# A change to a kernel

A Trainium2 kernel in Tile for eight cores. Each change is traced through the code before it is run; then its result is given, and at the end why.

## The inputs

From the reference program:

~~~python
D_MODEL = 1024
BATCH = 1
SEQ = 1024
DEPTH = 1
A_W = D_MODEL // 2
CONV_A = 31
B_W = D_MODEL // 2
CONV_B = 3
C_HEADS = 8
C_HEAD_DIM = 64
C_W = C_HEADS * C_HEAD_DIM
Q_BLOCK = 128
M_HEADS = 4
M_HEAD_DIM = 64
M_W = M_HEADS * M_HEAD_DIM
MEM_LEN = 256
N_BRANCH = 4
ALPHA = (2.0 * DEPTH) ** 0.25
BETA = (8.0 * DEPTH) ** -0.25
LN_EPS = 1e-5
SPLITS = (
    2 * A_W, A_W,
    B_W, B_W, B_W, B_W,
    C_W, C_W, C_W, C_HEADS, C_W,
    M_W, M_W,
    N_BRANCH * D_MODEL,
)
IN_COLS = sum(SPLITS)
SPLIT_CUTS = tuple(int(c) for c in np.cumsum(SPLITS)[:-1])
kernel_name = 'hybrid_gated_conformer_shortconv_fox_memxattn'
_drawn_inputs = setup_float32
def setup_float32(seed: int = 0) -> dict:
    key = jax.random.key(0)
    ks = jax.random.split(key, 20)
    f32 = jnp.float32
    nrm = lambda k, shape, scale: jax.random.normal(k, shape, f32) * scale
    return {
        'x': nrm(ks[0], (BATCH, SEQ, D_MODEL), 1.0),
        'mem': nrm(ks[1], (BATCH, MEM_LEN, D_MODEL), 1.0),
        'w_in': nrm(ks[2], (DEPTH, D_MODEL, IN_COLS), D_MODEL ** -0.5),
        'b_forget': jax.random.uniform(ks[3], (DEPTH, C_HEADS), f32, 1.0, 5.0),
        'conv_a_w': nrm(ks[4], (DEPTH, CONV_A, A_W), CONV_A ** -0.5),
        'conv_a_b': nrm(ks[5], (DEPTH, A_W), 0.02),
        'ln_a_g': 1.0 + nrm(ks[6], (DEPTH, A_W), 0.05),
        'ln_a_b': nrm(ks[7], (DEPTH, A_W), 0.02),
        'conv_b_w': nrm(ks[8], (DEPTH, CONV_B, B_W), CONV_B ** -0.5),
        'w_kv_mem': nrm(ks[9], (DEPTH, D_MODEL, 2 * M_W), D_MODEL ** -0.5),
        'mem_ln_g': 1.0 + nrm(ks[10], (D_MODEL,), 0.05),
        'mem_ln_b': nrm(ks[11], (D_MODEL,), 0.02),
        'p_a': nrm(ks[12], (DEPTH, A_W, D_MODEL), BETA * A_W ** -0.5),
        'p_b': nrm(ks[13], (DEPTH, B_W, D_MODEL), BETA * B_W ** -0.5),
        'p_c': nrm(ks[14], (DEPTH, C_W, D_MODEL), BETA * C_W ** -0.5),
        'p_m': nrm(ks[15], (DEPTH, M_W, D_MODEL), BETA * M_W ** -0.5),
        'w_out': nrm(ks[16], (DEPTH, D_MODEL, D_MODEL), BETA * D_MODEL ** -0.5),
        'ln_g': 1.0 + nrm(ks[17], (DEPTH, D_MODEL), 0.05),
        'ln_b': nrm(ks[18], (DEPTH, D_MODEL), 0.02),
    }
def setup_float32(seed=0):
    import zlib
    import numpy as np
    out = dict(_drawn_inputs(seed))
    spreads = {}
    factors = {'mem': 5.878,
     'b_forget': 188.16,
     'conv_a_b': 64.0,
     'ln_a_g': 200.0,
     'ln_a_b': 200.0,
     'w_kv_mem': 5.636,
     'mem_ln_g': 8.0,
     'mem_ln_b': 22.44,
     'p_m': 5.514,
     'ln_b': 2.909,
     'conv_a_w': 2.865,
     'conv_b_w': 8.0,
     'p_b': 8.0,
     'p_c': 64.0}
    for name, (base, spread) in spreads.items():
        noise = np.random.default_rng([zlib.crc32(name.encode()), seed]).standard_normal(out[name].shape)
        drawn = base * np.exp(spread * noise) if base else spread * noise
        out[name] = __import__('jax').numpy.asarray(drawn.astype(out[name].dtype))
    for name, factor in factors.items():
        out[name] = (out[name] * factor).astype(out[name].dtype)
    return out
def setup_inputs():
    return {k: jnp.asarray(v).astype(jnp.bfloat16) for k, v in setup_float32(0).items()}
~~~

## The kernel

This version passes the check below. Parts that the changes do not touch are left out, as marked.

~~~python
import concourse.bass as bass
from concourse import mybir
BF = mybir.dt.bfloat16
F32 = mybir.dt.float32
ALU = mybir.AluOpType
ACT = mybir.ActivationFunctionType
AX = mybir.AxisListType
ds = bass.ds
GROUPS = [list(range(8))]
ALPHA = 2.0 ** 0.25
EPS = 1e-5
O_AU, O_AV, O_AG = 0, 512, 1024
O_BH, O_BB, O_BC, O_BG = 1536, 2048, 2560, 3072
O_Q, O_K, O_V, O_F, O_CG = 3584, 4096, 4608, 5120, 5128
O_MQ, O_MG, O_G = 5640, 5896, 6152
def input_shard_spec():
    return {}
def kernel(tc, ins, outs):
    nc = tc.nc
    x = ins["x"][0]
    mem = ins["mem"][0]
    w_in = ins["w_in"][0].rearrange("(k p) c -> p k c", p=128)
    out = outs[0][0]
    cp = tc.sbuf_pool(name="const", bufs=1)
    rp = tc.sbuf_pool(name="roll", bufs=2)
    p1 = tc.psum_pool(name="p1", bufs=4)
    p2 = tc.psum_pool(name="p2", bufs=2)
    bp = tc.sbuf_pool(name="big", bufs=9)
    ORD = {mybir.EngineType.PE, mybir.EngineType.SP, mybir.EngineType.DVE, mybir.EngineType.Activation}
    with cp as cp, rp as rp, p1 as p1, p2 as p2, bp as bp, tc.manual_schedule(engines=ORD):
        T = lambda shape, dt, name: cp.tile(shape, dt, name=name)
        def big(shape):
            return bp.tile(shape, BF, name="wbig")
        def ps1(dt=F32):
# ... lines 35 to 97 stand in the diff
                                base=0, pattern=[[-1, 128]], channel_multiplier=1)
        maskn = T([128, 128], BF, "maskn")
        nc.gpsimd.memset(maskn[:], 0.0)
        nc.gpsimd.affine_select(out=maskn[:], in_=maskn[:], compare_op=ALU.is_ge, fill=-1e30,
                                base=0, pattern=[[-1, 128]], channel_multiplier=1)
        triu = T([128, 128], F32, "triu")
# ... lines 104 to 106 left out
        onesf = T([128, 128], F32, "onesf")
        nc.gpsimd.memset(onesf[:], 1.0)
        nhalf = T([128, 1], F32, "nhalf")
        nc.gpsimd.memset(nhalf[:], -0.5)
        onesb = T([128, 128], BF, "onesb")
        nc.gpsimd.memset(onesb[:], 1.0)
        rev32 = T([32, 32], BF, "rev32")
        nc.gpsimd.memset(rev32[:], 0.0)
        nc.gpsimd.affine_select(out=rev32[:], in_=rev32[:], compare_op=ALU.not_equal, fill=1.0,
                                base=-31, pattern=[[1, 32]], channel_multiplier=1)
        rev4 = T([4, 4], BF, "rev4")
# ... lines 118 to 129 stand in the diff
        nc.gpsimd.memset(rawb[:], 0.0)
        nc.gpsimd.dma_start(out=rawa[1:32, 0:64], in_=ins["conv_a_w"][0][:, ds(gc64, 64)])
        nc.gpsimd.dma_start(out=rawa[0:31, 64:128], in_=ins["conv_a_w"][0][:, ds(gc64, 64)])
        nc.gpsimd.dma_start(out=rawb[1:4, 0:64], in_=ins["conv_b_w"][0][:, ds(gc64, 64)])
        nc.gpsimd.dma_start(out=rawb[0:3, 64:128], in_=ins["conv_b_w"][0][:, ds(gc64, 64)])
        cab16 = T([128, 1], BF, "cab16")
        for h in range(2):
            nc.gpsimd.dma_start(
                out=cab16[64 * h:64 * h + 64, :],
                in_=ins["conv_a_b"][0, ds(gc64, 64)].rearrange("(c o) -> c o", o=1),
            )
        lag16 = T([128, 4], BF, "lag16")
# ... lines 142 to 159 stand in the diff
        def transpose8(dst, src):
            pt = ps1(BF)
            for k in range(8):
                nc.tensor.transpose(pt[:, k * 128:(k + 1) * 128], src[:, k * 128:(k + 1) * 128], ident[:])
            evac(dst, pt[:].rearrange("p (k r) -> p k r", k=8))
        def proj(w, h):
            ps = ps1()
            for k in range(8):
                nc.tensor.matmul(ps[:], lhsT=w[:, k, :], rhs=xT[:, k, h * 512:(h + 1) * 512],
                                 start=(k == 0), stop=(k == 7))
            return ps
        xT = T([128, 8, 1024], BF, "xT")
        qa = T([67, 1024], BF, "qa")
# ... lines 173 to 179 stand in the diff
            nc.scalar.mul(out=qa[0:64, sl], in_=ps[0:64, :], mul=0.125)
            nc.vector.tensor_copy(out=ka[0:64, sl], in_=ps[64:128, :])
        def f_vf(g):
            ps = ps1()
            for i4 in range(4):
                i = g * 4 + i4
                for k in range(8):
# ... lines 187 to 213 stand in the diff
            val = T([128, nl], BF, name + "v")
            nc.vector.tensor_scalar(out=val[:], in0=ps[:, 0:nl], scalar1=scale, scalar2=None, op0=ALU.mult)
            wt = T([128, nl, 64], BF, name)
            nc.gpsimd.tensor_tensor(
                out=wt[:],
                in0=val[:].unsqueeze(2).to_broadcast([128, nl, 64]),
                in1=e64[:].unsqueeze(1).to_broadcast([128, nl, 64]),
                op=ALU.mult,
            )
# ... lines 223 to 242 stand in the diff
            nc.scalar.activation(out=sg[:], in_=ps[64:128, :], func=ACT.Tanh, scale=0.5)
            for ph in range(2):
                nc.vector.scalar_tensor_tensor(
                    out=ha[64 * ph:64 * ph + 64, 16 + h * 256:16 + h * 256 + 256],
                    in0=sg[:].rearrange("p (t f) -> p t f", f=2)[:, :, ph],
                    scalar=1.0,
                    in1=ps[0:64, :].rearrange("p (t f) -> p t f", f=2)[:, :, ph],
                    op0=ALU.add, op1=ALU.mult)
        send_a = T([64, 8, 2, 128], BF, "send_a")
        send_b = T([64, 8, 2, 128], BF, "send_b")
        gc = T([64, 1024], BF, "gc")
        def f_cg(h):
            ps = proj(w_cg, h)
            th = rp.tile([128, 512], BF, name="th")
            nc.scalar.activation(out=th[:], in_=ps[:], func=ACT.Tanh, scale=0.5)
            nc.vector.scalar_tensor_tensor(out=gc[:, h * 512:(h + 1) * 512], in0=th[0:64, :], scalar=1.0,
                                           in1=ps[0:64, :], op0=ALU.add, op1=ALU.mult)
            nc.vector.scalar_tensor_tensor(
                out=send_a[:, h * 4:h * 4 + 4, 1, :],
                in0=th[64:128, :].rearrange("p (s r) -> p s r", r=128), scalar=1.0,
                in1=ps[64:128, :].rearrange("p (s r) -> p s r", r=128), op0=ALU.add, op1=ALU.mult)
        cva = {}
        def f_conva(part):
# ... lines 266 to 271 left out
            if part == 1:
                for ph in range(2):
                    nc.scalar.activation(
                        out=send_a[:, :, 0, :].rearrange("p s (t f) -> p s t f", f=2)[:, :, :, ph],
                        in_=psa[64 * ph:64 * ph + 64, :].rearrange("p (s t) -> p s t", s=8),
                        func=ACT.Identity, bias=cab[64 * ph:64 * ph + 64, :])
        recv_a = T([128, 4, 256], BF, "recv_a")
        recv_b = T([128, 4, 256], BF, "recv_b")
        def exchange(recv, send, stream):
            with tc.collective(replica_groups=GROUPS, shared_outs=[recv[:]], sems=1, stream=stream) as cc:
                inc = cc.remote_dma_broadcast_einops(
# ... lines 283 to 291 stand in the diff
            bcb = rp.tile([128, 512], BF, name="bcb")
            nc.scalar.copy(out=bcb[:], in_=pA[:])
            bst[h] = bcb
        def f_b2(h):
            bcb = bst[h]
            pB = proj(w_b2, h)
# ... lines 298 to 308 left out
        def f_convb():
            psb = ps1()
            for s in range(2):
                nc.tensor.matmul(psb[:], lhsT=wcb[:, 2 * s:2 * s + 2, :].rearrange("p f c -> p (f c)"),
                                 rhs=hb[:, 16 - s:16 - s + 512], start=(s == 0), stop=(s == 1))
            for ph in range(2):
                nc.vector.tensor_tensor(
# ... lines 316 to 341 stand in the diff
                nc.vector.bn_stats(out=st[:, h, :], in_=src[:, h * 512:(h + 1) * 512])
            nc.vector.bn_aggr(out=mv[:], in_=st[:])
# ... lines 344 to 378 stand in the diff
            for k in range(8):
# ... lines 380 to 391 stand in the diff
            n = (i + 1) * 128
            ps = ps2()
            for c0 in range(0, n, 512):
                c1 = min(n, c0 + 512)
                nc.tensor.matmul(ps[:, c0:c1], lhsT=qa[:, i * 128:(i + 1) * 128], rhs=ka[:, c0:c1],
                                 start=True, stop=(c1 < n))
            nc.tensor.matmul(ps[:, n - 128:n], lhsT=ident[:], rhs=maskn[:], start=False, stop=True)
            nm = rp.tile([128, 1], F32, name="nm", bufs=4)
# ... lines 400 to 406 left out
        def att_t(i):
            n = (i + 1) * 128
            pb = PB[i][0]
            pt = ps1(BF)
# ... lines 411 to 415 left out
        def att_v(i):
            pbt, rs = PT[i], PB[i][1]
            po = ps1()
# ... lines 419 to 422 left out
        def f_zc():
            pt = ps1(BF)
            for i in range(8):
                nc.tensor.transpose(pt[0:64, i * 128:(i + 1) * 128], oN[:, i, :], ident[:])
            nc.vector.tensor_tensor(out=send_b[:, :, 1, :], in0=pt[0:64, :].rearrange("p (s r) -> p s r", r=128),
                                    in1=gc[:].rearrange("p (s r) -> p s r", r=128), op=ALU.mult)
        gt = T([128, 4, 1024], BF, "gt")
        def f_g(i):
            n, h, w = w_g[i]
            ps = ps1()
# ... lines 433 to 590 stand in the diff
~~~

## The check

Each version is built for the chip and then run in the instruction-level simulator with its race detector on. The run must end, and the outputs must be finite and agree with the reference within bounds. A version can fail by a data race, a semaphore race, a deadlock, NaN or inf, wrong values, a read of memory that it has not written, or a refusal by the build. The simulator fills memory that was never written with NaN and refuses most reads of bytes that still belong to an earlier tile. Tile gives a tile its slot at its first write; tiles of one tag take their slots in the order in which the code first writes them, while other ready work may be reordered; a deadlock over slots is found when the kernel is built. The race detector takes semaphore waits and drains, with what follows from them, as order. Queue order serves between TensorE's matmuls and transposes, except in the row-tile case below; on another engine it does not order a compute instruction's write after an earlier compute instruction's read, whatever the distance. It also counts as data races, when nothing orders them, two engines on one PSUM bank and 32-partition quadrant, reads included; two matmuls from different row tiles of one tiling mode into one bank and quadrant; and two Pool instructions in which different Q7 cores both read or both write the same 16 partitions, the cores being counted from each operand's start partition. A wait on an engine's compute instruction covers its earlier compute instructions. Most reads of SBUF or PSUM bytes last written under another tensor's name are refused, padding included.

## Change 1, to the kernel above

~~~diff
--- before.py
+++ after.py
@@ -35,63 +35,6 @@
             return p1.tile([128, 512 if dt == F32 else 1024], dt, name="bank")
         def ps2():
             return p2.tile([128, 1024], F32, name="bank2")
-        xr = []
-        def load_x(lo, hi, srcap):
-            for i in range(lo, hi):
-                t = rp.tile([128, 1024], BF, name="xr", bufs=8)
-                nc.sync.dma_start(out=t[:], in_=srcap[i * 128:(i + 1) * 128, :])
-                xr.append(t)
-        def wpair(name, o1, o2):
-            t = T([128, 8, 128], BF, name)
-            nc.sync.dma_start(out=t[:, :, 0:64], in_=w_in[:, :, ds(c64 + o1, 64)])
-            nc.sync.dma_start(out=t[:, :, 64:128], in_=w_in[:, :, ds(c64 + o2, 64)])
-            return t
-        load_x(0, 4, x)
-        pid = nc.sync.partition_id()
-        c64 = pid * 64
-        w_qk = wpair("w_qk", O_Q, O_K)
-        w_vf = T([128, 8, 65], BF, "w_vf")
-        nc.sync.dma_start(out=w_vf[:, :, 0:64], in_=w_in[:, :, ds(c64 + O_V, 64)])
-        nc.sync.dma_start(out=w_vf[:, :, 64:65], in_=w_in[:, :, ds(pid + O_F, 1)])
-        load_x(4, 8, x)
-        w_a = wpair("w_a", O_AU, O_AV)
-        w_cg = wpair("w_cg", O_CG, O_AG)
-        w_b1 = wpair("w_b1", O_BC, O_BB)
-        w_b2 = wpair("w_b2", O_BH, O_BG)
-        xo = T([128, 1024], BF, "xo")
-        nc.sync.dma_start(out=xo[:], in_=x[ds(pid * 128, 128), :])
-        load_x(0, 2, mem)
-        memr = xr[8:]
-        w_kv = big([128, 8, 512])
-        nc.sync.dma_start(out=w_kv[:], in_=ins["w_kv_mem"][0].rearrange("(k p) c -> p k c", p=128))
-        mgb = T([128, 1024], BF, "mgb")
-        mbb = T([128, 1024], BF, "mbb")
-        nc.sync.dma_start(out=mgb[:], in_=ins["mem_ln_g"][:].unsqueeze(0).to_broadcast([128, 1024]))
-        nc.sync.dma_start(out=mbb[:], in_=ins["mem_ln_b"][:].unsqueeze(0).to_broadcast([128, 1024]))
-        w_m = big([128, 8, 512])
-        nc.sync.dma_start(out=w_m[:], in_=w_in[:, :, O_MQ:O_MQ + 512])
-        w_g = []
-        for n in (3, 1, 0, 2):
-            for h in range(2):
-                t = big([128, 8, 512])
-                o = O_G + n * 1024 + h * 512
-                nc.sync.dma_start(out=t[:], in_=w_in[:, :, o:o + 512])
-                w_g.append((n, h, t))
-        pw = {}
-        for nm, kt in (("p_m", 2), ("p_b", 4), ("p_a", 4), ("p_c", 4)):
-            pw[nm] = big([128, kt, 1024])
-            pat = "(k p) d -> p k d" if nm == "p_m" else "(p k) d -> p k d"
-            nc.sync.dma_start(out=pw[nm][:], in_=ins[nm][0].rearrange(pat, k=kt))
-        w_o = [big([128, 4, 1024]) for _ in range(2)]
-        for h in range(2):
-            nc.sync.dma_start(
-                out=w_o[h][:],
-                in_=ins["w_out"][0].rearrange("(k p) d -> p k d", p=128)[:, 4 * h:4 * h + 4, :],
-            )
-        lng = T([128, 1024], BF, "w_qk")
-        lnb = T([128, 1024], BF, "w_a")
-        nc.sync.dma_start(out=lng[:], in_=ins["ln_g"][0:1, :].to_broadcast([128, 1024]))
-        nc.sync.dma_start(out=lnb[:], in_=ins["ln_b"][0:1, :].to_broadcast([128, 1024]))
         ident = T([128, 128], BF, "ident")
         nc.gpsimd.memset(ident[:], 0.0)
         nc.gpsimd.affine_select(out=ident[:], in_=ident[:], compare_op=ALU.not_equal, fill=1.0,
@@ -118,12 +61,31 @@
         nc.gpsimd.memset(rev4[:], 0.0)
         nc.gpsimd.affine_select(out=rev4[:], in_=rev4[:], compare_op=ALU.not_equal, fill=1.0,
                                 base=-3, pattern=[[1, 4]], channel_multiplier=1)
+        xr = []
+        def load_x(i, srcap, eng):
+            t = rp.tile([128, 1024], BF, name="xr", bufs=8)
+            eng.dma_start(out=t[:], in_=srcap[i * 128:(i + 1) * 128, :])
+            xr.append(t)
+        def wpair(name, o1, o2):
+            t = T([128, 8, 128], BF, name)
+            nc.sync.dma_start(out=t[:, :, 0:64], in_=w_in[:, :, ds(c64 + o1, 64)])
+            nc.sync.dma_start(out=t[:, :, 64:128], in_=w_in[:, :, ds(c64 + o2, 64)])
+            return t
+        for i in range(4):
+            load_x(i, x, nc.scalar if i % 2 else nc.sync)
+        pid = nc.sync.partition_id()
+        c64 = pid * 64
+        apid = nc.scalar.partition_id()
         gpid = nc.gpsimd.partition_id()
         gc64 = gpid * 64
+        w_qk = wpair("w_qk", O_Q, O_K)
+        for i in range(4, 8):
+            load_x(i, x, nc.sync)
+        w_vf = T([128, 8, 65], BF, "w_vf")
+        nc.sync.dma_start(out=w_vf[:, :, 0:64], in_=w_in[:, :, ds(c64 + O_V, 64)])
+        nc.sync.dma_start(out=w_vf[:, :, 64:65], in_=w_in[:, :, ds(pid + O_F, 1)])
         bfg = T([128, 1], BF, "bfg")
-        nc.gpsimd.dma_start(
-            out=bfg[:], in_=ins["b_forget"][:, ds(gpid, 1)].to_broadcast([128, 1])
-        )
+        nc.scalar.dma_start(out=bfg[:], in_=ins["b_forget"][:, ds(apid, 1)].to_broadcast([128, 1]))
         rawa = T([32, 128], BF, "rawa")
         rawb = T([4, 128], BF, "rawb")
         nc.gpsimd.memset(rawa[:], 0.0)
@@ -142,18 +104,59 @@
         lab16 = T([128, 4], BF, "lab16")
         nc.gpsimd.dma_start(out=lag16[:], in_=ins["ln_a_g"][0].rearrange("(p k) -> p k", k=4))
         nc.gpsimd.dma_start(out=lab16[:], in_=ins["ln_a_b"][0].rearrange("(p k) -> p k", k=4))
+        w_a = wpair("w_a", O_AU, O_AV)
+        w_cg = wpair("w_cg", O_CG, O_AG)
+        load_x(0, mem, nc.sync)
+        load_x(1, mem, nc.sync)
+        memr = xr[8:]
+        xo = T([128, 1024], BF, "xo")
+        nc.sync.dma_start(out=xo[:], in_=x[ds(pid * 128, 128), :])
+        w_b1 = wpair("w_b1", O_BC, O_BB)
+        w_b2 = wpair("w_b2", O_BH, O_BG)
+        mgb = T([128, 1024], BF, "mgb")
+        mbb = T([128, 1024], BF, "mbb")
+        nc.sync.dma_start(out=mgb[:], in_=ins["mem_ln_g"][:].unsqueeze(0).to_broadcast([128, 1024]))
+        nc.sync.dma_start(out=mbb[:], in_=ins["mem_ln_b"][:].unsqueeze(0).to_broadcast([128, 1024]))
+        w_kv = T([128, 8, 64], BF, "w_kv")
+        nc.sync.dma_start(
+            out=w_kv[:], in_=ins["w_kv_mem"][0].rearrange("(k p) c -> p k c", p=128)[:, :, ds(c64, 64)])
+        w_m = big([128, 8, 512])
+        nc.sync.dma_start(out=w_m[:], in_=w_in[:, :, O_MQ:O_MQ + 512])
+        recv_k = bp.tile([64, 8, 256], F32, name="wbig")
+        w_g = []
+        for n in (3, 1, 0, 2):
+            for h in range(2):
+                t = big([128, 8, 512])
+                o = O_G + n * 1024 + h * 512
+                nc.sync.dma_start(out=t[:], in_=w_in[:, :, o:o + 512])
+                w_g.append((n, h, t))
+        pw = {}
+        for nm, kt in (("p_m", 2), ("p_b", 4), ("p_a", 4), ("p_c", 4)):
+            pw[nm] = big([128, kt, 1024])
+            pat = "(k p) d -> p k d" if nm == "p_m" else "(p k) d -> p k d"
+            nc.sync.dma_start(out=pw[nm][:], in_=ins[nm][0].rearrange(pat, k=kt))
+        w_o = [big([128, 4, 1024]) for _ in range(2)]
+        for h in range(2):
+            nc.sync.dma_start(
+                out=w_o[h][:],
+                in_=ins["w_out"][0].rearrange("(k p) d -> p k d", p=128)[:, 4 * h:4 * h + 4, :],
+            )
+        lng = T([128, 1024], BF, "w_qk")
+        lnb = T([128, 1024], BF, "w_a")
+        nc.sync.dma_start(out=lng[:], in_=ins["ln_g"][0:1, :].to_broadcast([128, 1024]))
+        nc.sync.dma_start(out=lnb[:], in_=ins["ln_b"][0:1, :].to_broadcast([128, 1024]))
         wz = T([128, 512], BF, "pm")
         nc.vector.memset(wz[:], 0.0)
-        lnw = T([128, 1], F32, "lnw")
-        nc.vector.memset(lnw[:], 1.0)
-        nc.scalar.activation(out=lnw[:], in_=lnw[:], func=ACT.Ln)
+        spw = T([128, 1], F32, "spw")
+        nc.vector.memset(spw[:], 0.0)
+        nc.scalar.activation(out=spw[:], in_=spw[:], func=ACT.Softplus)
         pw0 = ps2()
         for _ in range(8):
             nc.tensor.matmul(pw0[:, 0:512], lhsT=wz[:, 0:128], rhs=wz[:], start=True, stop=True)
         flip = [0]
         def evac(out_, in_):
             flip[0] += 1
-            if flip[0] % 5 in (1, 3, 0):
+            if flip[0] % 3 != 2:
                 nc.vector.tensor_copy(out=out_, in_=in_)
             else:
                 nc.scalar.copy(out=out_, in_=in_)
@@ -173,7 +176,8 @@
         ka = T([67, 1024], BF, "ka")
         nc.gpsimd.memset(qa[64:67, :], 1.0)
         v = T([128, 8, 64], BF, "v")
-        ft = T([128, 8], F32, "ft")
+        sp = T([128, 8], F32, "sp")
+        nbf = T([128, 1], F32, "nbf")
         def f_qk(h):
             ps = proj(w_qk, h)
             sl = slice(h * 512, (h + 1) * 512)
@@ -187,27 +191,20 @@
                     nc.tensor.matmul(ps[:, i4 * 65:i4 * 65 + 65], lhsT=xT[:, k, i * 128:(i + 1) * 128],
                                      rhs=w_vf[:, k, :], start=(k == 0), stop=(k == 7))
             pv = ps[:, 0:260].rearrange("p (i c) -> p i c", c=65)
-            nc.vector.tensor_scalar(out=ft[:, g * 4:g * 4 + 4], in0=pv[:, :, 64], scalar1=bff[:],
-                                    scalar2=None, op0=ALU.add)
+            nc.scalar.activation(out=sp[:, g * 4:g * 4 + 4], in_=pv[:, :, 64], func=ACT.Softplus,
+                                 scale=-1.0, bias=nbf[:])
             nc.vector.tensor_copy(out=v[:, g * 4:g * 4 + 4, :], in_=pv[:, :, 0:64])
         for i in range(4):
             transpose8(xT[:, :, i * 128:(i + 1) * 128], xr[i])
         f_qk(0)
+        nc.vector.tensor_scalar(out=nbf[:], in0=bfg[:], scalar1=-1.0, scalar2=None, op0=ALU.mult)
+        for i in range(4, 8):
+            transpose8(xT[:, :, i * 128:(i + 1) * 128], xr[i])
+        f_vf(0)
+        f_vf(1)
+        f_qk(1)
         e64 = T([128, 64], BF, "e64")
         nc.vector.tensor_tensor(out=e64[:], in0=ident[:, 0:64], in1=ident[:, 64:128], op=ALU.add)
-        cab = T([128, 1], F32, "cab")
-        nc.vector.tensor_copy(out=cab[:], in_=cab16[:])
-        bff = T([128, 1], F32, "bff")
-        nc.vector.tensor_copy(out=bff[:], in_=bfg[:])
-        lag = T([128, 4], F32, "lag")
-        nc.vector.tensor_scalar(out=lag[:], in0=lag16[:], scalar1=0.5, scalar2=None, op0=ALU.mult)
-        lab = T([128, 4], F32, "lab")
-        nc.vector.tensor_scalar(out=lab[:], in0=lab16[:], scalar1=0.5, scalar2=None, op0=ALU.mult)
-        f_vf(0)
-        for i in range(4, 8):
-            transpose8(xT[:, :, i * 128:(i + 1) * 128], xr[i])
-        f_vf(1)
-        f_qk(1)
         def conv_weights(raw, rev, nl, scale, name):
             ps = ps1()
             nc.tensor.matmul(ps[:, 0:nl], lhsT=raw[:], rhs=rev[:], start=True, stop=True)
@@ -223,20 +220,12 @@
             return wt
         wca = conv_weights(rawa, rev32, 32, 0.5, "wca")
         wcb = conv_weights(rawb, rev4, 4, 1.0, "wcb")
-        na = T([128, 8], F32, "na")
-        nc.vector.scalar_tensor_tensor(out=na[:], in0=ft[:], scalar=-1.0, in1=ft[:], op0=ALU.mult, op1=ALU.min)
-        ef = T([128, 8], F32, "ef")
-        nc.scalar.activation(out=ef[:], in_=na[:], func=ACT.Exp)
-        l1 = T([128, 8], F32, "l1")
-        nc.scalar.activation(out=l1[:], in_=ef[:], func=ACT.Ln, bias=1.0)
-        lf = T([128, 8], F32, "lf")
-        nc.vector.scalar_tensor_tensor(out=lf[:], in0=ft[:], scalar=0.0, in1=l1[:], op0=ALU.min, op1=ALU.subtract)
-        ex = T([128, 9], F32, "ex")
-        nc.vector.memset(ex[:, 0:1], 0.0)
-        nc.vector.tensor_tensor_scan(out=ex[:, 1:9], data0=onesf[:, 0:8], data1=lf[:], initial=0.0,
-                                     op0=ALU.mult, op1=ALU.add)
         ha = T([128, 16 + 512], BF, "ha")
+        hb = T([128, 16 + 512], BF, "hb")
         nc.gpsimd.memset(ha[:, 0:16], 0.0)
+        nc.gpsimd.memset(hb[:, 0:16], 0.0)
+        wca = conv_weights(rawa, rev32, 32, 0.5, "wca")
+        wcb = conv_weights(rawb, rev4, 4, 1.0, "wcb")
         def f_a(h):
             ps = proj(w_a, h)
             sg = rp.tile([64, 512], BF, name="sg")
@@ -283,9 +272,7 @@
                     recv[:], send[:].rearrange("p s t r -> p (s t r)"), remote_sem=cc.sems[0],
                     rearrange="R (c k) (S f) -> S (R c) k f", sizes={"k": 4})
                 cc.wait_inc(cc.sems[0], inc, acquire=[recv[:]])
-        hb = T([128, 16 + 512], BF, "hb")
         gb = T([128, 512], BF, "gb")
-        nc.gpsimd.memset(hb[:, 0:16], 0.0)
         bst = {}
         def f_b1(h):
             pA = proj(w_b1, h)
@@ -316,26 +303,6 @@
                     out=send_b[:, :, 0, :].rearrange("p s (t f) -> p s t f", f=2)[:, :, :, ph],
                     in0=psb[64 * ph:64 * ph + 64, :].rearrange("p (s t) -> p s t", s=8),
                     in1=gb[64 * ph:64 * ph + 64, :].rearrange("p (s t) -> p s t", s=8), op=ALU.mult)
-        xTo = T([128, 8, 128], BF, "xTo")
-        f_a(0)
-        pc = ps1()
-        nc.tensor.matmul(pc[:, 0:8], lhsT=triu[:], rhs=lf[:], start=True, stop=False)
-        nc.tensor.matmul(pc[:, 0:8], lhsT=onesf[:], rhs=ex[:, 0:8], start=False, stop=True)
-        hml = T([128, 8, 3], BF, "hml")
-        r1 = T([128, 8], F32, "r1")
-        r2 = T([128, 8], F32, "r2")
-        nc.vector.tensor_scalar(out=r1[:], in0=pc[:, 0:8], scalar1=-1.0, scalar2=None, op0=ALU.mult)
-        nc.vector.tensor_copy(out=hml[:, :, 0], in_=r1[:])
-        nc.vector.tensor_tensor(out=r2[:], in0=r1[:], in1=hml[:, :, 0], op=ALU.subtract)
-        nc.vector.tensor_copy(out=hml[:, :, 1], in_=r2[:])
-        nc.vector.tensor_tensor(out=r1[:], in0=r2[:], in1=hml[:, :, 1], op=ALU.subtract)
-        nc.vector.tensor_copy(out=hml[:, :, 2], in_=r1[:])
-        f_a(1)
-        pr = ps2()
-        for j in range(8):
-            nc.tensor.matmul(pr[0:3, j * 128:(j + 1) * 128], lhsT=hml[:, j, :], rhs=ident[:], start=True, stop=True)
-        nc.vector.tensor_copy(out=ka[64:67, :], in_=pr[0:3, :])
-        transpose8(xTo[:], xo)
         def layer_norm_stats(src, mv):
             st = rp.tile([128, 2, 6], F32, name="bnst")
             for h in range(2):
@@ -344,35 +311,42 @@
             nc.vector.tensor_scalar(out=mv[:, 1:2], in0=mv[:, 1:2], scalar1=EPS, scalar2=None, op0=ALU.add)
             nc.gpsimd.tensor_tensor(out=mv[:, 1:2], in0=mv[:, 1:2], in1=nhalf[:], op=ALU.pow)
         mnT = T([128, 8, 256], BF, "mnT")
-        mns = []
-        def mem_ln(t):
-            mv = rp.tile([128, 2], F32, name="mv")
+        mns, mvs = [], []
+        def mem_stats(t):
+            mv = rp.tile([128, 2], F32, name="mvm")
             layer_norm_stats(memr[t], mv)
+            mvs.append(mv)
+        def mem_apply(t):
             mf = rp.tile([128, 1024], F32, name="mf", bufs=1)
             mn = rp.tile([128, 1024], BF, name="mn", bufs=2)
-            nc.vector.tensor_scalar(out=mf[:], in0=memr[t][:], scalar1=mv[:, 0:1], scalar2=mv[:, 1:2],
+            nc.gpsimd.tensor_scalar(out=mf[:], in0=memr[t][:], scalar1=mvs[t][:, 0:1], scalar2=mvs[t][:, 1:2],
                                     op0=ALU.subtract, op1=ALU.mult)
             nc.gpsimd.tensor_tensor(out=mf[:], in0=mf[:], in1=mgb[:], op=ALU.mult)
             nc.gpsimd.tensor_tensor(out=mn[:], in0=mf[:], in1=mbb[:], op=ALU.add)
             mns.append(mn)
-        mkT = T([128, 2, 256], F32, "mkT")
-        mvv = T([128, 2, 256], BF, "mvv")
-        def f_mnt():
+        def f_mnt(t):
+            transpose8(mnT[:, :, t * 128:(t + 1) * 128], mns[t])
+        send_k = T([64, 256], F32, "w_vf")
+        send_v = T([128, 128], BF, "send_v")
+        recv_v = T([128, 8, 128], BF, "recv_v")
+        def f_kv():
+            ps = ps1()
+            for k in range(8):
+                nc.tensor.matmul(ps[0:64, 0:256], lhsT=w_kv[:, k, :], rhs=mnT[:, k, :],
+                                 start=(k == 0), stop=(k == 7))
+            nc.scalar.copy(out=send_k[:], in_=ps[0:64, 0:256])
+            ps = ps1()
             for t in range(2):
-                transpose8(mnT[:, :, t * 128:(t + 1) * 128], mns[t])
-        def f_mk(j):
-            ps = ps1()
-            for k in range(8):
-                nc.tensor.matmul(ps[:, 0:256], lhsT=w_kv[:, k, j * 128:(j + 1) * 128], rhs=mnT[:, k, :],
-                                 start=(k == 0), stop=(k == 7))
-            nc.scalar.copy(out=mkT[:, j, :], in_=ps[:, 0:256])
-        def f_mv(t):
-            ps = ps1()
-            for k in range(8):
-                nc.tensor.matmul(ps[:, 0:256], lhsT=mnT[:, k, t * 128:(t + 1) * 128], rhs=w_kv[:, k, 256:512],
-                                 start=(k == 0), stop=(k == 7))
-            nc.scalar.copy(out=mvv[:, t, :], in_=ps[:, 0:256])
-        mq = T([128, 2, 128], F32, "mq")
+                for k in range(8):
+                    nc.tensor.matmul(ps[:, t * 64:t * 64 + 64], lhsT=mnT[:, k, t * 128:(t + 1) * 128],
+                                     rhs=w_kv[:, k, :], start=(k == 0), stop=(k == 7))
+            nc.scalar.copy(out=send_v[:], in_=ps[:, 0:128])
+            with tc.collective(replica_groups=GROUPS, shared_outs=[recv_k[:], recv_v[:]], sems=2, stream="kv") as cc:
+                i1 = cc.remote_dma_broadcast_einops(recv_k[:], send_k[:], remote_sem=cc.sems[0], repeat="R p f -> S p R f")
+                i2 = cc.remote_dma_broadcast_einops(recv_v[:], send_v[:], remote_sem=cc.sems[1], repeat="R p f -> S p R f")
+                cc.wait_inc(cc.sems[0], i1, acquire=[recv_k[:]])
+                cc.wait_inc(cc.sems[1], i2, acquire=[recv_v[:]])
+        mq = T([64, 4, 128], F32, "mq")
         mgt = T([128, 2, 128], BF, "mgt")
         def f_mq(j):
             ps = ps1()
@@ -380,12 +354,49 @@
                 nc.tensor.matmul(ps[:, 0:128], lhsT=w_m[:, k, j * 128:(j + 1) * 128], rhs=xTo[:, k, :],
                                  start=(k == 0), stop=(k == 7))
             if j < 2:
-                nc.scalar.mul(out=mq[:, j, :], in_=ps[:, 0:128], mul=0.125)
+                for hh in range(2):
+                    nc.scalar.mul(out=mq[:, 2 * j + hh, :], in_=ps[64 * hh:64 * hh + 64, 0:128], mul=0.125)
             else:
                 th = rp.tile([128, 128], BF, name="thm")
                 nc.scalar.activation(out=th[:], in_=ps[:, 0:128], func=ACT.Tanh, scale=0.5)
                 nc.vector.scalar_tensor_tensor(out=mgt[:, j - 2, :], in0=th[:], scalar=1.0, in1=ps[:, 0:128],
                                                op0=ALU.add, op1=ALU.mult)
+        pm = T([128, 4, 256], BF, "pm")
+        sm4 = T([128, 4], F32, "sm4")
+        rm4 = T([128, 4], F32, "rm4")
+        mx = T([128, 4], F32, "mx")
+        pmT = T([128, 8, 128], BF, "pmT")
+        z_m = T([128, 2, 128], BF, "z_m")
+        def m_s():
+            psm = ps2()
+            for h in range(4):
+                nc.tensor.matmul(psm[:, h * 256:(h + 1) * 256], lhsT=mq[:, h, :], rhs=recv_k[:, h, :],
+                                 start=True, stop=True)
+            nc.vector.tensor_reduce(out=mx[:], in_=psm[:].rearrange("p (h m) -> p h m", h=4), axis=AX.X,
+                                    op=ALU.max, negate=True)
+            for h in range(4):
+                nc.scalar.activation(out=pm[:, h, :], in_=psm[:, h * 256:(h + 1) * 256], func=ACT.Exp,
+                                     bias=mx[:, h:h + 1], accum_out=sm4[:, h:h + 1])
+            nc.vector.reciprocal(out=rm4[:], in_=sm4[:])
+            for h in range(4):
+                nc.gpsimd.tensor_scalar(out=pm[:, h, :], in0=pm[:, h, :], scalar1=rm4[:, h:h + 1], scalar2=None,
+                                        op0=ALU.mult)
+        def m_t():
+            pt = ps1(BF)
+            for h in range(4):
+                for t in range(2):
+                    o = (h * 2 + t) * 128
+                    nc.tensor.transpose(pt[:, o:o + 128], pm[:, h, t * 128:(t + 1) * 128], ident[:])
+            nc.vector.tensor_copy(out=pmT[:].rearrange("p a b -> p (a b)"), in_=pt[:])
+        def m_o():
+            for j in range(2):
+                po = ps1()
+                for hh in range(2):
+                    h = 2 * j + hh
+                    for t in range(2):
+                        nc.tensor.matmul(po[64 * hh:64 * hh + 64, 0:128], lhsT=recv_v[:, 4 + h, t * 64:t * 64 + 64],
+                                         rhs=pmT[:, h * 2 + t, :], start=(t == 0), stop=(t == 1))
+                nc.vector.tensor_tensor(out=z_m[:, j, :], in0=po[:, 0:128], in1=mgt[:, j, :], op=ALU.mult)
         oN = T([128, 8, 64], BF, "oN")
         S, PB, PT = {}, {}, {}
         def att_s(i):
@@ -433,158 +444,182 @@
             for k in range(8):
                 nc.tensor.matmul(ps[:], lhsT=xTo[:, k, :], rhs=w[:, k, :], start=(k == 0), stop=(k == 7))
             nc.scalar.activation(out=gt[:, n, h * 512:(h + 1) * 512], in_=ps[:], func=ACT.Tanh, scale=0.5)
-        fill = [lambda: f_conva(0), lambda: f_conva(1), lambda: f_cg(0), lambda: f_cg(1), "a",
-                lambda: f_b1(0), lambda: f_b2(0), f_mnt, lambda: (f_mk(0), f_mk(1)), lambda: (f_mv(0), f_mv(1)),
-                lambda: (f_mq(0), f_mq(1)), lambda: (f_mq(2), f_mq(3)),
-                lambda: f_b1(1), lambda: f_b2(1), f_convb
-                ] + [(lambda i=i: f_g(i)) for i in range(8)]
-        def filler():
-            if fill:
-                f = fill.pop(0)
-                if f == "a":
-                    exchange(recv_a, send_a, "a")
-                    f = fill.pop(0)
-                f()
+        yv = recv_a[:, :, 0:128]
+        agv = recv_a[:, :, 128:256]
+        bc4 = lambda a: a.unsqueeze(1).to_broadcast([128, 4, 128])
+        mu = T([128, 128], F32, "mu")
+        yc = T([128, 4, 128], F32, "qa")
+        sq = T([128, 4, 128], BF, "sq")
+        u = T([128, 4, 128], F32, "ka")
+        ut = T([128, 4, 128], BF, "hb")
+        uh = T([128, 4, 128], BF, "ha")
+        za = T([128, 4, 128], BF, "za")
+        rsc = T([128, 1], F32, "rsc")
+        dg = T([128, 128], F32, "dg")
+        def a_sum():
+            ps = ps1()
+            for k in range(4):
+                nc.tensor.matmul(ps[:, 0:128], lhsT=onesb[:], rhs=yv[:, k, :], start=(k == 0), stop=(k == 3))
+            nc.vector.tensor_scalar(out=mu[:], in0=ps[:, 0:128], scalar1=1.0 / 512, scalar2=None, op0=ALU.mult)
+            nc.vector.tensor_tensor(out=yc[:], in0=yv, in1=bc4(mu[:]), op=ALU.subtract)
+            nc.scalar.activation(out=sq[:], in_=yc[:], func=ACT.Square)
+        def a_var():
+            ps = ps1()
+            for k in range(4):
+                nc.tensor.matmul(ps[:, 0:1], lhsT=sq[:, k, :], rhs=onesb[:, 0:1], start=(k == 0), stop=(k == 3))
+            nc.vector.tensor_scalar(out=rsc[:], in0=ps[:, 0:1], scalar1=1.0 / 512, scalar2=EPS,
+                                    op0=ALU.mult, op1=ALU.add)
+            nc.gpsimd.tensor_tensor(out=rsc[:], in0=rsc[:], in1=nhalf[:], op=ALU.pow)
+            nc.gpsimd.tensor_scalar(out=dg[:], in0=ident[:], scalar1=rsc[:], scalar2=None, op0=ALU.mult)
+        def a_out():
+            ps = ps1()
+            nc.tensor.matmul(ps[:, 0:128], lhsT=onesf[:], rhs=dg[:], start=True, stop=True)
+            nc.vector.tensor_tensor(out=u[:], in0=yc[:], in1=bc4(ps[:, 0:128]), op=ALU.mult)
+            for k in range(4):
+                nc.scalar.activation(out=ut[:, k, :], in_=u[:, k, :], func=ACT.Tanh, bias=lab[:, k:k + 1],
+                                     scale=lag[:, k:k + 1])
+                nc.gpsimd.tensor_scalar(out=uh[:, k, :], in0=u[:, k, :], scalar1=lag[:, k:k + 1],
+                                        scalar2=lab[:, k:k + 1], op0=ALU.mult, op1=ALU.add)
+            nc.vector.scalar_tensor_tensor(out=za[:], in0=ut[:], scalar=1.0, in1=uh[:], op0=ALU.add, op1=ALU.mult)
+            nc.vector.tensor_tensor(out=za[:], in0=za[:], in1=agv, op=ALU.mult)
+        acc = rp.tile([128, 1024], F32, name="mf", bufs=1)
+        mg = T([128, 1024], BF, "w_b1")
+        def branch(n, z, kt, p, h, first=False, last=False):
+            sl = slice(h * 512, (h + 1) * 512)
+            ps = ps1()
+            for k in range(kt):
+                nc.tensor.matmul(ps[:], lhsT=z[:, k, :], rhs=p[:, k, sl], start=(k == 0), stop=(k == kt - 1))
+            if first:
+                nc.vector.scalar_tensor_tensor(out=acc[:, sl], in0=gt[:, n, sl], scalar=1.0, in1=ps[:],
+                                               op0=ALU.add, op1=ALU.mult)
+            else:
+                tmp = rp.tile([128, 512], F32, name="xr", bufs=8)
+                nc.vector.scalar_tensor_tensor(out=tmp[:], in0=gt[:, n, sl], scalar=1.0, in1=ps[:],
+                                               op0=ALU.add, op1=ALU.mult)
+                eng = nc.vector if last else nc.gpsimd
+                eng.tensor_tensor(out=(mg if last else acc)[:, sl], in0=acc[:, sl], in1=tmp[:], op=ALU.add)
+        xTo = T([128, 8, 128], BF, "xTo")
+        f_a(0)
+        ex = T([128, 9], F32, "ex")
+        nc.vector.memset(ex[:, 0:1], 0.0)
+        nc.vector.tensor_tensor_scan(out=ex[:, 1:9], data0=onesf[:, 0:8], data1=sp[:], initial=0.0,
+                                     op0=ALU.mult, op1=ALU.add)
+        pc = ps1()
+        nc.tensor.matmul(pc[:, 0:8], lhsT=triu[:], rhs=sp[:], start=True, stop=False)
+        nc.tensor.matmul(pc[:, 0:8], lhsT=onesf[:], rhs=ex[:, 0:8], start=False, stop=True)
+        hml = T([128, 8, 3], BF, "hml")
+        r2 = T([128, 8], F32, "r2")
+        r3 = T([128, 8], F32, "r3")
+        nc.vector.tensor_copy(out=hml[:, :, 0], in_=pc[:, 0:8])
+        nc.vector.tensor_tensor(out=r2[:], in0=pc[:, 0:8], in1=hml[:, :, 0], op=ALU.subtract)
+        nc.vector.tensor_copy(out=hml[:, :, 1], in_=r2[:])
+        nc.vector.tensor_tensor(out=r3[:], in0=r2[:], in1=hml[:, :, 1], op=ALU.subtract)
+        nc.vector.tensor_copy(out=hml[:, :, 2], in_=r3[:])
+        f_a(1)
+        pr = ps2()
+        for j in range(8):
+            nc.tensor.matmul(pr[0:3, j * 128:(j + 1) * 128], lhsT=hml[:, j, :], rhs=ident[:], start=True, stop=True)
+        nc.scalar.copy(out=ka[64:67, 0:512], in_=pr[0:3, 0:512])
+        nc.vector.tensor_copy(out=ka[64:67, 512:1024], in_=pr[0:3, 512:1024])
+        cab = T([128, 1], F32, "cab")
+        nc.vector.tensor_copy(out=cab[:], in_=cab16[:])
+        lag = T([128, 4], F32, "lag")
+        nc.vector.tensor_scalar(out=lag[:], in0=lag16[:], scalar1=0.5, scalar2=None, op0=ALU.mult)
+        lab = T([128, 4], F32, "lab")
+        nc.vector.tensor_scalar(out=lab[:], in0=lab16[:], scalar1=0.5, scalar2=None, op0=ALU.mult)
+        f_conva(0)
         att_s(0)
         att_s(1)
-        filler()
+        mem_stats(0)
+        mem_stats(1)
+        mem_apply(0)
+        mem_apply(1)
+        transpose8(xTo[:], xo)
+        f_conva(1)
+        L = lambda f, *a: (lambda: f(*a))
+        fill = [L(f_cg, 0), L(f_cg, 1), L(exchange, recv_a, send_a, "a"), L(f_b1, 0), L(f_b2, 0),
+                L(f_b1, 1), L(f_mnt, 0), L(f_mnt, 1), L(f_mq, 0), L(f_mq, 1), L(f_kv), L(f_b2, 1), L(f_mq, 2), L(f_mq, 3),
+                L(f_g, 0), L(f_convb), L(f_g, 1), L(f_g, 2)]
         for i in range(8):
-            if i in (0, 1):
-                mem_ln(i)
             att_t(i)
             if i < 6:
                 att_s(i + 2)
-            filler()
+            if fill:
+                fill.pop(0)()
             att_v(i)
-            filler()
+            for _ in range(2 if i < 7 else 1):
+                if fill:
+                    fill.pop(0)()
+        while fill:
+            fill.pop(0)()
         f_zc()
         exchange(recv_b, send_b, "b")
-        psm = ps2()
-        for h in range(4):
-            b = 64 * (h % 2)
-            sl_ = (h % 2) * 2 + h // 2
-            nc.tensor.matmul(psm[:, sl_ * 256:(sl_ + 1) * 256], lhsT=mq[b:b + 64, h // 2, :],
-                             rhs=mkT[b:b + 64, h // 2, :], start=True, stop=True)
-        mx = T([128, 4], F32, "mx")
-        nc.vector.tensor_reduce(out=mx[:], in_=psm[:].rearrange("p (h m) -> p h m", h=4), axis=AX.X, op=ALU.max,
-                                negate=True)
-        pm = T([128, 4, 256], BF, "pm")
-        sm4 = T([128, 4], F32, "sm4")
-        for h in range(4):
-            nc.scalar.activation(out=pm[:, h, :], in_=psm[:, h * 256:(h + 1) * 256], func=ACT.Exp,
-                                 bias=mx[:, h:h + 1], accum_out=sm4[:, h:h + 1])
-        rm4 = T([128, 4], F32, "rm4")
-        nc.vector.reciprocal(out=rm4[:], in_=sm4[:])
-        for h in range(4):
-            nc.vector.tensor_scalar(out=pm[:, h, :], in0=pm[:, h, :], scalar1=rm4[:, h:h + 1], scalar2=None,
-                                    op0=ALU.mult)
-        filler()
-        filler()
-        pt = ps1(BF)
-        for h in range(4):
-            for t in range(2):
-                o = (h * 2 + t) * 128
-                nc.tensor.transpose(pt[:, o:o + 128], pm[:, h, t * 128:(t + 1) * 128], ident[:])
-        pmT = T([128, 8, 128], BF, "pmT")
-        nc.vector.tensor_copy(out=pmT[:].rearrange("p a b -> p (a b)"), in_=pt[:])
-        filler()
-        z_m = T([128, 2, 128], BF, "z_m")
-        for j in range(2):
-            po = ps1()
-            for hh in range(2):
-                h = 2 * j + hh
-                for t in range(2):
-                    nc.tensor.matmul(po[64 * hh:64 * hh + 64, 0:128], lhsT=mvv[:, t, h * 64:(h + 1) * 64],
-                                     rhs=pmT[:, (hh * 2 + j) * 2 + t, :], start=(t == 0), stop=(t == 1))
-            nc.vector.tensor_tensor(out=z_m[:, j, :], in0=po[:, 0:128], in1=mgt[:, j, :], op=ALU.mult)
-        filler()
-        yv = recv_a[:, :, 0:128]
-        agv = recv_a[:, :, 128:256]
-        bc4 = lambda a: a.unsqueeze(1).to_broadcast([128, 4, 128])
-        ps = ps1()
-        for k in range(4):
-            nc.tensor.matmul(ps[:, 0:128], lhsT=onesb[:], rhs=yv[:, k, :], start=(k == 0), stop=(k == 3))
-        mu = T([128, 128], F32, "mu")
-        nc.vector.tensor_scalar(out=mu[:], in0=ps[:, 0:128], scalar1=1.0 / 512, scalar2=None, op0=ALU.mult)
-        yc = T([128, 4, 128], F32, "qa")
-        nc.vector.tensor_tensor(out=yc[:], in0=yv, in1=bc4(mu[:]), op=ALU.subtract)
-        sq = T([128, 4, 128], BF, "sq")
-        nc.scalar.activation(out=sq[:], in_=yc[:], func=ACT.Square)
-        filler()
-        ps = ps1()
-        for k in range(4):
-            nc.tensor.matmul(ps[:, 0:1], lhsT=sq[:, k, :], rhs=onesb[:, 0:1], start=(k == 0), stop=(k == 3))
-        rsc = T([128, 1], F32, "rsc")
-        nc.vector.tensor_scalar(out=rsc[:], in0=ps[:, 0:1], scalar1=1.0 / 512, scalar2=EPS, op0=ALU.mult, op1=ALU.add)
-        nc.gpsimd.tensor_tensor(out=rsc[:], in0=rsc[:], in1=nhalf[:], op=ALU.pow)
-        dg = T([128, 128], F32, "dg")
-        nc.vector.tensor_scalar(out=dg[:], in0=ident[:], scalar1=rsc[:], scalar2=None, op0=ALU.mult)
-        filler()
-        filler()
-        ps = ps1()
-        nc.tensor.matmul(ps[:, 0:128], lhsT=onesf[:], rhs=dg[:], start=True, stop=True)
-        rstd = ps[:, 0:128]
-        u = T([128, 4, 128], F32, "ka")
-        nc.vector.tensor_tensor(out=u[:], in0=yc[:], in1=bc4(rstd), op=ALU.mult)
-        ut = T([128, 4, 128], BF, "ut")
-        uh = T([128, 4, 128], BF, "uh")
-        for k in range(4):
-            nc.scalar.activation(out=ut[:, k, :], in_=u[:, k, :], func=ACT.Tanh, bias=lab[:, k:k + 1],
-                                 scale=lag[:, k:k + 1])
-            nc.vector.tensor_scalar(out=uh[:, k, :], in0=u[:, k, :], scalar1=lag[:, k:k + 1],
-                                    scalar2=lab[:, k:k + 1], op0=ALU.mult, op1=ALU.add)
-        za = T([128, 4, 128], BF, "za")
-        nc.vector.scalar_tensor_tensor(out=za[:], in0=ut[:], scalar=1.0, in1=uh[:], op0=ALU.add, op1=ALU.mult)
-        nc.vector.tensor_tensor(out=za[:], in0=za[:], in1=agv, op=ALU.mult)
-        while fill:
-            filler()
-        acc = rp.tile([128, 1024], F32, name="mf", bufs=1)
-        mg = T([128, 1024], BF, "w_b1")
-        def branch(n, z, kt, p, first=False, last=False):
+        a_sum()
+        f_g(3)
+        m_s()
+        f_g(4)
+        a_var()
+        f_g(5)
+        m_t()
+        a_out()
+        f_g(6)
+        m_o()
+        f_g(7)
+        xs = T([128, 1024], F32, "wca")
+        nc.gpsimd.tensor_scalar(out=xs[:], in0=xo[:], scalar1=ALPHA, scalar2=None, op0=ALU.mult)
+        zbv = recv_b[:, :, 0:128]
+        zcv = recv_b[:, :, 128:256]
+        for h in range(2):
+            branch(3, z_m[:], 2, pw["p_m"], h, first=True)
+        for h in range(2):
+            branch(1, zbv, 4, pw["p_b"], h)
+        for h in range(2):
+            branch(0, za[:], 4, pw["p_a"], h)
+        for h in range(2):
+            branch(2, zcv, 4, pw["p_c"], h, last=True)
+        mT = T([128, 8, 128], BF, "w_cg")
+        pouts = [ps1(), ps1()]
+        for q in range(2):
+            pt = ps2()
+            ptb = pt[:, 0:256].bitcast(BF) if hasattr(pt[:, 0:256], "bitcast") else None
+            for k in range(4):
+                kk = 4 * q + k
+                nc.tensor.transpose(ptb[:, k * 128:(k + 1) * 128], mg[:, kk * 128:(kk + 1) * 128], ident[:])
+            evac(mT[:, 4 * q:4 * q + 4, :].rearrange("p a b -> p (a b)"), ptb)
+            for h in range(2):
+                for k in range(4 * q, 4 * q + 4):
+                    nc.tensor.matmul(pouts[h][:], lhsT=mT[:, k, :], rhs=w_o[k // 4][:, k % 4, h * 512:(h + 1) * 512],
+                                     start=(k == 0), stop=(k == 7))
+        st = rp.tile([128, 2, 6], F32, name="bnst")
+        for h in range(2):
+            sl = slice(h * 512, (h + 1) * 512)
+            nc.vector.scalar_tensor_tensor(out=xs[:, sl], in0=pouts[h][:], scalar=0.25, in1=xs[:, sl],
+                                           op0=ALU.mult, op1=ALU.add)
+            nc.vector.bn_stats(out=st[:, h, :], in_=xs[:, sl])
+        mv = rp.tile([128, 2], F32, name="mv")
+        nc.vector.bn_aggr(out=mv[:], in_=st[:])
+        rst = T([128, 1], F32, "rst")
+        nc.vector.tensor_scalar(out=rst[:], in0=mv[:, 1:2], scalar1=EPS, scalar2=None, op0=ALU.add)
+        nc.gpsimd.tensor_tensor(out=rst[:], in0=rst[:], in1=nhalf[:], op=ALU.pow)
+        fin = T([128, 1024], BF, "w_b2")
+        for h in range(2):
+            sl = slice(h * 512, (h + 1) * 512)
+            nc.vector.scalar_tensor_tensor(out=xs[:, sl], in0=xs[:, sl], scalar=mv[:, 0:1], in1=lng[:, sl],
+                                           op0=ALU.subtract, op1=ALU.mult)
+        allr = cp.tile([128, 8, 1024], BF, name="xT")
+        for h in range(2):
+            sl = slice(h * 512, (h + 1) * 512)
+            nc.vector.scalar_tensor_tensor(out=fin[:, sl], in0=xs[:, sl], scalar=rst[:], in1=lnb[:, sl],
+                                           op0=ALU.mult, op1=ALU.add)
+        with tc.collective(replica_groups=GROUPS, shared_outs=[allr[:]], sems=2, stream="f") as cc:
+            incs = []
             for h in range(2):
                 sl = slice(h * 512, (h + 1) * 512)
-                ps = ps1()
-                for k in range(kt):
-                    nc.tensor.matmul(ps[:], lhsT=z[:, k, :], rhs=p[:, k, sl], start=(k == 0), stop=(k == kt - 1))
-                if first:
-                    nc.vector.scalar_tensor_tensor(out=acc[:, sl], in0=gt[:, n, sl], scalar=1.0, in1=ps[:],
-                                                   op0=ALU.add, op1=ALU.mult)
-                else:
-                    tmp = rp.tile([128, 512], F32, name="xr", bufs=8)
-                    nc.vector.scalar_tensor_tensor(out=tmp[:], in0=gt[:, n, sl], scalar=1.0, in1=ps[:],
-                                                   op0=ALU.add, op1=ALU.mult)
-                    eng = nc.vector if last else nc.gpsimd
-                    eng.tensor_tensor(out=(mg if last else acc)[:, sl], in0=acc[:, sl], in1=tmp[:], op=ALU.add)
-        xs = T([128, 1024], F32, "wca")
-        nc.vector.tensor_scalar(out=xs[:], in0=xo[:], scalar1=ALPHA, scalar2=None, op0=ALU.mult)
-        zbv = recv_b[:, :, 0:128]
-        zcv = recv_b[:, :, 128:256]
-        branch(3, z_m[:], 2, pw["p_m"], first=True)
-        branch(1, zbv, 4, pw["p_b"])
-        branch(0, za[:], 4, pw["p_a"])
-        branch(2, zcv, 4, pw["p_c"], last=True)
-        mT = T([128, 8, 128], BF, "w_cg")
-        pt = ps1(BF)
-        for k in range(8):
-            nc.tensor.transpose(pt[:, k * 128:(k + 1) * 128], mg[:, k * 128:(k + 1) * 128], ident[:])
-        nc.vector.tensor_copy(out=mT[:].rearrange("p a b -> p (a b)"), in_=pt[:])
-        rr = xs
+                incs.append(cc.remote_dma_broadcast_einops(
+                    allr[:, :, sl], fin[:, sl], remote_sem=cc.sems[h], repeat="R p f -> S p R f"))
+            for h in range(2):
+                sl = slice(h * 512, (h + 1) * 512)
+                cc.wait_inc(cc.sems[h], incs[h], acquire=[allr[:, :, sl]])
         for h in range(2):
             sl = slice(h * 512, (h + 1) * 512)
-            ps = ps1()
-            for k in range(8):
-                nc.tensor.matmul(ps[:], lhsT=mT[:, k, :], rhs=w_o[k // 4][:, k % 4, sl], start=(k == 0), stop=(k == 7))
-            nc.vector.scalar_tensor_tensor(out=rr[:, sl], in0=ps[:], scalar=0.25, in1=xs[:, sl],
-                                           op0=ALU.mult, op1=ALU.add)
-        mv = rp.tile([128, 2], F32, name="mv")
-        layer_norm_stats(rr, mv)
-        nc.vector.tensor_scalar(out=rr[:], in0=rr[:], scalar1=mv[:, 0:1], scalar2=mv[:, 1:2],
-                                op0=ALU.subtract, op1=ALU.mult)
-        nc.vector.tensor_tensor(out=rr[:], in0=rr[:], in1=lng[:], op=ALU.mult)
-        fin = T([128, 1024], BF, "w_b2")
-        nc.vector.tensor_tensor(out=fin[:], in0=rr[:], in1=lnb[:], op=ALU.add)
-        allr = cp.tile([128, 8, 1024], BF, name="xT")
-        with tc.collective(replica_groups=GROUPS, shared_outs=[allr[:]], sems=1) as cc:
-            inc = cc.remote_dma_broadcast_einops(allr[:], fin[:], remote_sem=cc.sems[0], repeat="R p f -> S p R f")
-            cc.wait_inc(cc.sems[0], inc, acquire=[allr[:]])
-        nc.sync.dma_start(out=out.rearrange("(r p) d -> p r d", p=128), in_=allr[:])
+            nc.sync.dma_start(out=out[:, sl].rearrange("(r p) d -> p r d", p=128), in_=allr[:, :, sl])
~~~

### Trace

1. The diff, hunk by hunk.
 - Loads move below the constant setup. `load_x` takes an engine, and some x loads and `bfg` go to `nc.scalar`.
 - `w_kv` leaves tag `wbig` and becomes a const tile [128,8,64]. `recv_k = bp.tile([64, 8, 256], F32, name="wbig")` joins that tag.
 - `spw` and Softplus replace the Exp/Ln chain. `sp` and `nbf` replace `ft` and `bff`, and `evac` alternates 2:1.
 - `f_vf`, `nbf` and `e64` are reordered. `conv_weights` calls stand twice, and the `hb` memset moves up.
 - Forget-gate sums now use `sp`, `r2`, `r3`. The `ka[64:67]` evacuation is split over ACT and DVE.
 - Memory LN is split into `mem_stats`/`mem_apply`, with Pool doing the apply.
 - K and V of the memory are computed per core (`f_kv`) and broadcast through collective "kv". `send_k` has tag `w_vf`; `recv_v` is const.
 - `mq` becomes [64,4,128]. `m_s`, `m_t`, `m_o`, `a_sum`, `a_var`, `a_out` become functions with tags `qa`, `ka`, `ha`, `hb`.
 - The fill list is new. The tail transposes into two `ps2` tiles, accumulates into two `ps1` tiles, and broadcasts the output in two halves.

2. Forget gate. Before, `lf` was min(f,0) minus ln(1+e^-|f|), and `r1` was the negated cumulative sum. Now `sp` = softplus(-f - b), because `scale=-1.0, bias=nbf[:]` and `nbf` = -`bfg`. That equals -`lf`, so `pc` already has the sign `r1` had. `nbf` is written after `f_qk(0)` and before `f_vf(0)`. With `b_forget` times 188.16, arguments lie near -188 to -940, plus a small projection, so the exponential goes to 0. `ex[:, 0:1]` is zeroed and the scan fills 1 to 8, so all of `ex[:, 0:8]` is written. The signs and first writes close.

3. ACT reads column 64 of `ps` while DVE copies columns 0 to 63 of the same bank. Is that a PSUM collision? The Trainium skill's PSUM page counts reads by two engines in one bank and quadrant as a collision. Both accesses are to one tile, and Tile serializes two engines on one bank within a tensor. The `pr` evacuation is milder: 0:512 and 512:1024 are F32 columns of separate 2 KiB banks.

4. The doubled `wca = conv_weights(...)`. The second tile of tag `wca` has one slot and waits for the first tile's release. The first tile has no reader after its Pool write, so it is released at once. The same holds for `wcav`, whose last reader is that Pool product. This is duplicated work with the same values; `f_conva` reads the second. No cycle arises here.

5. Rotated tags. `xr` has 8 slots and 10 row tiles: the mem tiles need `xr[0]` and `xr[1]` free, which `transpose8` of those blocks gives with no dependence on mem. `send_k` is 1024 bytes in a `w_vf` slot of 8*65*2 = 1040, and `f_vf(1)` is traced earlier. `uh` and `ut` take `ha` and `hb` after `f_conva(1)` and `f_convb`; `yc` and `u` take `qa` and `ka` after `att_s(7)`. `mf` has one slot, passed from `mem_apply(0)` to (1) to `acc`. These close.

6. Tag `wbig`, with `bufs=9`. Which tile holds which slot? The `bp.tile` calls run `w_m`, `recv_k`, `w_g`..., but a slot goes to a tile at its first write, and first writes keep code order. First writes by the code:
 - #1 `w_m`
 - #2 to #9 the eight `w_g` tiles
 - #10 `p_m`, #11 `p_b`, #12 `p_a`, #13 `p_c`
 - #14 and #15 the two `w_o`
 - #16 `recv_k`, first written inside `f_kv`, called much later through `fill`.
 The first nine fill all slots. #10 needs one release, #15 needs six, and #16 needs seven.

7. Can seven releases happen before `recv_k` is needed? PE is in `ORD`, so it runs in code order. The reader is `rhs=recv_k[:, h, :]` in `m_s`. The fill list puts `f_kv` before `f_mq` 2 and 3, then `f_g(0)`, `f_convb`, `f_g(1)`, `f_g(2)`. After the list come `a_sum()`, `f_g(3)`, `m_s()`, `f_g(4)`, `a_var()`, `f_g(5)`.
 PE work before `m_s` frees `w_m` (after `f_mq(3)`) and `w_g` 0 to 3: five tiles. They go to `p_m`, `p_b`, `p_a`, `p_c` and `w_o[0]`. The sixth, for `w_o[1]`, is freed by `f_g(4)`; the seventh, for `recv_k`, by `f_g(5)`. Both stand behind `m_s` on PE.

8. Could another tile be released sooner? `p_m` to `p_c` are read in `branch`, and `w_o` in the final projection, all after `m_s`. So none of #10 to #15 frees a slot early. The cycle is: `m_s` matmul waits for the receive into `recv_k`; that receive waits for the seventh freed slot; that slot waits for `f_g(5)`; and `f_g(5)` waits behind `m_s` on PE. The old code had no such cycle: all sixteen of its `wbig` tiles were first written by SP loads in allocation order, and `recv_a`/`recv_b` were const tiles.

9. Does the early `tile()` call for `recv_k` rescue it? Had it reserved the second slot, `w_m`, `recv_k` and seven `w_g` tiles would make nine and the rest would drain. The call writes nothing, so it reserves nothing. Step 7 stands.

10. Remaining places. In `m_s`, `mq` and `recv_k` both span partitions 0 to 63 in F32, and the head index equals the source core: cores 0 to 3 hold K heads, 4 to 7 V heads, matching `recv_v[:, 4 + h, ...]`. `pmT` uses `h * 2 + t` consistently. Pool's new `tensor_scalar` operands are all SBUF. The tail holds two of four `ps1` banks in `pouts`, with transposes in `ps2`, so each accumulation group has its own bank. Both halves of `fin` are written before the sends. No other failure shows; the middle of `att_s` and `f_conva` is left out and not needed.

11. Ranking. The slot cycle on `wbig` follows from code order and is independent of timing. It is met when the kernel is built, before any value could be compared. The forecast is a deadlock over slots, with `recv_k` as the sixteenth first write into nine slots and only five releases ahead of its reader.

Verdict before the run: it deadlocks (chance of passing: 5 in 100).

### Result

The version deadlocked.

~~~text
concourse.bass_interp.DeadlockException: Deadlock detected!
Tile wbig_239 (needed by I-241, InstDMACopy from kernel.py::140) is waiting for a slot of tag 'wbig' (without tag= or offset=, a tile's tag is its name) of pool 'big' (bufs=9); all of that tag's slots are held by wbig_222, wbig_224, wbig_226, wbig_228, wbig_230, wbig_232, wbig_234, wbig_236, wbig_238.
If the tiles on a line above must be live at the same time, raise bufs= for their tag or give some of them another tag.
Core 0, ins I-244, InstDMACopy from kernel.py::146 deadlocked waiting for instruction I-241, InstDMACopy from kernel.py::140 to start in instruction I-244
Core 0, ins I-245, InstDMACopy from kernel.py::147 deadlocked waiting for instruction I-244, InstDMACopy from kernel.py::146 to start in instruction I-245
Core 0, ins I-855, InstRemoteDMABroadcastHostgenTriggerAnt from kernel.py::344 deadlocked waiting for instruction I-241, InstDMACopy from kernel.py::140 to start in instruction I-855
Core 0, ins I-857, InstRemoteDMABroadcastHostgenTriggerAnt from kernel.py::345 deadlocked waiting for instruction I-855, InstRemoteDMABroadcastHostgenTriggerAnt from kernel.py::344 to complete in instruction I-857
Core 0, ins I-857, InstRemoteDMABroadcastHostgenTriggerAnt from kernel.py::345 deadlocked waiting for instruction I-241, InstDMACopy from kernel.py::140 to start in instruction I-857
Core 0, ins I-858, InstRemoteDMABroadcastHostgenTriggerAnt from kernel.py::346 deadlocked waiting for instruction I-855, InstRemoteDMABroadcastHostgenTriggerAnt from kernel.py::344 to complete in instruction I-858
Core 0, ins I-858, InstRemoteDMABroadcastHostgenTriggerAnt from kernel.py::346 deadlocked waiting for instruction I-857, InstRemoteDMABroadcastHostgenTriggerAnt from kernel.py::345 to start in instruction I-858
Core 0, ins I-859, InstRemoteWaitInc from kernel.py::347 deadlocked waiting for instruction I-857, InstRemoteDMABroadcastHostgenTriggerAnt from kernel.py::345 to complete in instruction I-859
[cut]
~~~

## Trying a fix

Step 7 found this. I-241, line 140, loads `w_o[1]`; the nine holders match `w_g` 4 to 7, `p_m` to `p_c` and `w_o[0]`. I-855 to I-858 (lines 344 to 346) serve `recv_k`. The message is cut. An early first write must give `recv_k` the second slot.

~~~diff
--- before.py
+++ after.py
@@ -124,4 +124,5 @@
         nc.sync.dma_start(out=w_m[:], in_=w_in[:, :, O_MQ:O_MQ + 512])
         recv_k = bp.tile([64, 8, 256], F32, name="wbig")
+        nc.vector.memset(recv_k[:, 0, 0:1], 0.0)
         w_g = []
         for n in (3, 1, 0, 2):
~~~

The first nine writes become `w_m`, `recv_k` and `w_g` 0 to 6. The other seven need `w_m`, `w_g` 0 to 3, `recv_k` and `w_g` 4 released, each without a later load. No bytes are added. The broadcast rewrites the memset element, and the collective's readiness must follow the DVE write. Risks are that ordering and a fault hidden in the large change, such as numerical disagreement or a race in the new tail. Chance of passing: 77 in 100.

The patched version deadlocked.

~~~text
concourse.bass_interp.DeadlockException: Deadlock detected!
Tile xr_193 (needed by I-194, InstDMACopy from kernel.py::67) is waiting for a slot of tag 'xr' (without tag= or offset=, a tile's tag is its name) of pool 'roll' (bufs=8); all of that tag's slots are held by xr_142, xr_144, xr_146, xr_148, xr_159, xr_161, xr_163, xr_165.
If the tiles on a line above must be live at the same time, raise bufs= for their tag or give some of them another tag.
Core 0, ins I-196, InstDMACopy from kernel.py::67 deadlocked waiting for instruction I-194, InstDMACopy from kernel.py::67 to start in instruction I-196
Core 0, ins I-198, InstDMACopy from kernel.py::113 deadlocked waiting for instruction I-196, InstDMACopy from kernel.py::67 to start in instruction I-198
[cut]
~~~

### A second try, on top of the first

The slot plan is untested; the patch fell short, as its memset set off a new cycle. The message, cut, shows `xr_193` (I-194, line 67), the first `mem` load, waiting for one of eight x tiles. On PE, `transpose8` of those follows the warm-up matmuls, which read `wz`. DVE is in `ORD`, and the `recv_k` memset precedes the one of `wz`. By tag order it waits for the first write of `w_m`, an SP load behind I-194. So I-194 waits for itself. The first write must stay between those of `w_m` and `w_g`, off DVE's queue. A small SP copy from F32 `nhalf` stands there in SP order; its Pool memset needs no load. Its completion is a DMA semaphore.

~~~diff
--- before.py
+++ after.py
@@ -124,5 +124,5 @@
         nc.sync.dma_start(out=w_m[:], in_=w_in[:, :, O_MQ:O_MQ + 512])
         recv_k = bp.tile([64, 8, 256], F32, name="wbig")
-        nc.vector.memset(recv_k[:, 0, 0:1], 0.0)
+        nc.sync.dma_start(out=recv_k[:, 0, 0:1], in_=nhalf[0:64, :])
         w_g = []
         for n in (3, 1, 0, 2):
~~~

SP now issues the `w_m` load, the copy, then the `w_g` loads, so tag order and queue order agree, and DVE reaches `wz` at once. The last seven `wbig` tiles take slots freed by `w_m`, `w_g` 0 to 3, `recv_k` and `w_g` 4. The copy is one element per partition in F32 on both sides. What remains is the ordering of remote writes after it, and value or race faults in code that has not yet run. Chance of passing: 77 in 100.

The patched version passed the check.

The run confirms that both slot cycles are gone; it ran in the simulator, and the patched version was not run on a chip. The patch cures the fault. In it the load of `w_g` 7 waits for the release of `w_m`, and that of `w_o[0]` for the release of `recv_k` after `m_s`. I-858 (line 346) sends `recv_v`, not `recv_k`. Neither "must" holds. By the same count, a DVE memset of `recv_k` placed before the load of `w_m` would take the first slot, wait for no tile of the tag and leave the same nine tiles as first holders. A tag whose earlier tiles are released in time would also avoid the cycles. The DVE memset before the load of `w_m` was not run.

## Why change 1 failed

A rotating tag serves its tiles in the order of their first writes, so a tile whose first write comes late waits until every earlier tile of the tag has been given its slot, whether or not its own reader needs those tiles. Before the change the tag held loads alone, issued by SP in that order, and no tile in it was filled from TensorE's results. An early first write has its own rule: it is bound by tag order and by its engine's fixed order together, and the two must not cross.

On a chip. The build stops while the instructions are being ordered, so no program exists and nothing reaches a chip.

The trace in hindsight. The trace reached the real cause; steps 6 and 7 decided it. The message stops one place sooner than the `recv_k` wait, at the sixth release, which step 7 also assigned to `f_g(4)`. Step 9's question, whether the early `tile()` call reserves a slot, is settled: the nine holders fit a `recv_k` that holds none. The doubled `conv_weights` of step 4, the PSUM sharing of step 3 and the forget-gate rewrite of step 2 also stand in the patched version, so they were harmless to this check. Step 10 left the unprinted lines of `att_s` and `f_conva` open; they were not needed. The first try counted the slots of `wbig` but did not follow the fixed order of DVE, where its memset stood ahead of that of `wz`.

To carry over. When a tile first written late joins a rotating tag, number the tag's first writes and count the releases that precede the tile's reader on an engine kept in code order; the place of the `tile()` call does not count. When a first write is moved early, check the fixed order of the engine that makes it as well.
